# A change to a kernel

A Trainium2 kernel in raw Bass. Each change is traced through the code before it is run; then its result is given, and at the end why.

## The inputs

From the reference program:

~~~python
D_MODEL = 1024
BATCH = 1
SEQ = 256
DEPTH = 2
DEC_BATCH = 8
DEC_SEQ = 8
PAST_LEN = 2048
PAGE_SIZE = 128
N_EVEN = (DEPTH + 1) // 2
N_ODD = DEPTH // 2
RET_HEADS = 4
RET_DK = D_MODEL // 8
RET_DV = D_MODEL // 8
ML_HEADS = 4
ML_DK = D_MODEL // 8
ML_DV = D_MODEL // 8
ML_CONV = 4
HG_HEADS = 8
HG_DK = D_MODEL // 8
HG_DV = D_MODEL // 8
D_FF = 2816
N_EXPERTS = 8
TOP_K = 2
D_FF_EXPERT = 2816
RET_CHUNK = 128
ML_CHUNK = 128
HG_CHUNK = 16
ROPE_BASE = 10000.0
EPS = 1e-6
FORGET_BIAS_LO = 3.0
FORGET_BIAS_HI = 6.0
RET_W = RET_HEADS * RET_DV
ML_W = ML_HEADS * ML_DV
HG_W = HG_HEADS * HG_DV
AB_SPLITS = (RET_HEADS * RET_DK, RET_HEADS * RET_DK, RET_W, RET_W,
             ML_HEADS * ML_DK, ML_HEADS * ML_DK, ML_W, ML_W, ML_HEADS, ML_HEADS)
AB_IN = sum(AB_SPLITS)
C_SPLITS = (HG_HEADS * HG_DK, HG_HEADS * HG_DK, HG_W, HG_W)
C_IN = sum(C_SPLITS)
kernel_name = 'hybrid_retnet_mlstm_hgrn2_moe_step'
~~~

The reference program's inputs, by name, type and shape:

~~~text
x_prompt: float32 [1, 256, 1024]
x_sample: float32 [8, 8, 1024]
state_ret: float32 [1, 8, 4, 128, 128]
state_mlstm_c: float32 [1, 8, 4, 128, 128]
state_mlstm_n: float32 [1, 8, 4, 128]
state_mlstm_m: float32 [1, 8, 4]
state_conv: float32 [1, 8, 3, 1024]
state_hgrn: float32 [1, 8, 8, 128, 128]
ln_mix: float32 [2, 1024]
ln_ffn: float32 [2, 1024]
ln_final: float32 [1024]
w_in_ab: float32 [1, 1024, 4104]
b_gates_ab: float32 [1, 8]
conv_w_ab: float32 [1, 4, 1024]
conv_b_ab: float32 [1, 1024]
ret_gn: float32 [1, 512]
ml_gn: float32 [1, 512]
w_out_ab: float32 [1, 1024, 1024]
w_in_c: float32 [1, 1024, 4096]
hg_lower: float32 [2, 1024]
hg_gn: float32 [1, 1024]
w_out_c: float32 [1, 1024, 1024]
w_ffn_gate: float32 [1, 1024, 2816]
w_ffn_up: float32 [1, 1024, 2816]
w_ffn_down: float32 [1, 2816, 1024]
w_router: float32 [1, 1024, 8]
b_router: float32 [1, 8]
w_moe_gate: float32 [1, 8, 1024, 2816]
w_moe_up: float32 [1, 8, 1024, 2816]
w_moe_down: float32 [1, 8, 2816, 1024]
~~~

## The kernel

This version passes the check below. Parts that the changes do not touch are left out, as marked.

~~~python
import math
from contextlib import ExitStack
import numpy as np
import concourse.bass as bass
from concourse import mybir
F32 = mybir.dt.float32
I32 = mybir.dt.int32
F32R = mybir.dt.float32r
ALU = mybir.AluOpType
ACT = mybir.ActivationFunctionType
AX = mybir.AxisListType
P = 128
D = 1024
KD = D // P
# ... lines 15 to 21 left out
DH = 128
# ... lines 23 to 31 left out
FC = 256
NFC = FF // FC
UNIT = 2048
DSTAGE = 2
DSPLIT = 2
NST = 3
CH = 1024
CHW = [1024, 1024, 768]
NCH = 3
NUNIT = 35
SLOT_OF = [int(s) for s in "01230123012301230123012301230120312"]
STAGE_OF = [int(s) for s in "01234560123456012345601234560123456"]
NSPLIT = 4
NSTAGE = 7
CAP = 128
NBLOCK = 3 * NE
NZERO = 12
BIG = 1024.0
GAMMA = [1.0 - 2.0 ** (-5.0 - h) for h in range(H4)]
GROUP = {"rq": 0, "rk": 1, "rv": 2, "rg": 3, "mq": 4, "mk": 5, "mv": 6, "mo": 7}
AB_STEPS = [(w.rstrip("0123456789"), int("0" + w.lstrip("abcdefghijklmnopqrstuvwxyz_"))) for w in """
    rq gates rk rope0 rope1 columns rv score0 score1 mq0 mq1 along weigh0 mq2 along weigh1 conv0 center0 conv1
    silu0 mq3 along state0 wh wl wh state1 conv2 wl score2 conv3 silu1 mk0 mk1 silu2 wh silu3 score3 weigh2 mk2
    along weigh3 silu4 wl state2 conv4 mv0 conv5 mk3 along state3 conv6 wh silu5 shift4 wh mv1 wl silu6 mv2 mv3
    conv7 center1 silu7 wl mv4 score4 mv5 mo0 weigh4 wh shift5 mo1 along state4 wl score5 wh center2 wl mo2
    finish4 weigh5 finish5 center3 center4 conv_out rg0 along state5 center5 var0 root0 shift6 score6 mo3 weigh6
    mix0 mix1 wh mix2 gate0 wl wh wl rg1 shift7 finish6 score7 mix3 gate1 rg2 along state6 rg3 along weigh7
    center6 finish7 state7 center7 mix4 wh gate2 gate3 n_out mix5 wl
""".split()]
C_GROUP = {"f": 2, "q": 0, "g": 6}
C_STEPS = [(w.rstrip("0123456789"), int("0" + w.lstrip("abcdefghijklmnopqrstuvwxyz_"))) for w in """
    f0 wh wl wh ms f1 forget0 f2 wh f3 ln0 wl forget1 forget2 forget3 q0 q1 wh wl scan0 q2 q3 f4 xa0 da1 f5 xa1
    pa0 wh wl la0 da2 la1 pa1 xa2 wl da3 pa2 xa3 rt f6 la2 f7 wh pa3 da4 da5 xa4 la3 la4 xa5 pa4 forget4 wl da6
    q4 forget5 sig1 pa5 forget6 la5 q5 xa6 la6 wh pa6 forget7 ln1 da7 scan1 xa7 q6 q7 wl la7 pa7 silu1 end0
    xend0 kend0 v0 xb0 v1 pb0 wh db1 wh xb1 wl lb0 turn0 lb1 v2 la8 v3 db2 pb1 v4 wl wh xb2 wl out0 v5 v6 pb2
# ... lines 67 to 74 stand in the diff
for _name, _width in (("ident", P), ("ones", P), ("inv_d", P), ("eps", 1), ("pick", 16), ("center", P),
                      ("cos", NT), ("sin", NT), ("decay", H4 * 320), ("qdec", H4 * SMP), ("kdec", 3 * H4),
                      ("mmask", 192), ("reset", NT), ("minrow", NT), ("level", 7 * P),
                      ("bmask", NB), ("hmask", NB // 2), ("rowbase", 3 * NE), ("tri", P), ("tie", 64), ("slot", CAP)):
    CONST[_name] = (_at, _width)
    _at += _width
NCONST = _at
NFIRST = CONST["pick"][0]
PRM = {}
_at = 0
for _name, _rows in (("ln_mix", 16), ("ln_ffn", 16), ("conv_w", 32), ("conv_b", 8),
                     ("ret_gn", 4), ("ml_gn", 4), ("hg_lower", 16), ("hg_gn", 8)):
    PRM[_name] = _at
    _at += _rows
NPRM = _at
def constants():
    c = np.zeros((P, NCONST), np.float32)
    def put(name, value):
        a, w = CONST[name]
        value = np.asarray(value, np.float64).reshape(len(value), w)
        c[:len(value), a:a + w] = value.astype(np.float32)
    p = np.arange(P)
    put("ident", np.eye(P))
    put("ones", np.ones((P, P)))
    put("inv_d", np.full((P, P), 1.0 / D))
    pick = np.zeros((P, 16))
    pick[:, KD - 1] = 1.0 / DH
    put("pick", pick)
    put("center", np.eye(P) - 1.0 / DH)
    half = DH // 2
    inv = (10000.0 ** (-(np.arange(half, dtype=np.float32) / np.float32(half)).astype(np.float64))).astype(np.float32)
    pos = np.concatenate([np.arange(TP), PAST + np.tile(np.arange(TS), NB)]).astype(np.float32)
    ang = (pos[None, :] * inv[:, None]).astype(np.float32).astype(np.float64)
    put("cos", np.concatenate([np.cos(ang), np.cos(ang)]))
    put("sin", np.concatenate([np.sin(ang), -np.sin(ang)]))
    scale = DH ** -0.5
# ... lines 111 to 116 left out
    for h, g in enumerate(GAMMA):
        decay[:, h, :TP] = np.where(t >= s, g ** np.maximum(t - s, 0), 0) * scale
        decay[:SMP, h, TP:] = np.where(same, g ** np.maximum(t8 - s8, 0), 0) * scale
        qdec[:, h, :] = (g ** (np.arange(SMP) % TS + 1.0))[None, :] * scale
# ... lines 121 to 149 left out
def trunk_kernel(nc, A, O):
    with ExitStack() as ctx:
# ... lines 152 to 154 left out
        def S(name):
            if name not in sems:
                sems[name] = ctx.enter_context(nc.semaphore(name))
            return sems[name]
# ... lines 159 to 164 left out
        AT_RING, AT_HT, AT_ARENA = 0, RING, RING + KD * NT
# ... lines 166 to 209 left out
        HEADS = ((0, 1, 2, 3, 4, 5), (6, 7))
        SQH = {"hn0": [region(NT * u, NT) for u in range(KD)],
               "hn1": [region(5120 + NT * u, NT) for u in range(KD)]}
# ... lines 213 to 216 left out
        OH = region(0, KD, NT)
# ... lines 218 to 228 left out
        HH = parts("h_hi", AT_HT, KD, NT)
        HL_A, HL_C, HL_O = parts("h_lo_a", AT_ARENA + 22064, KD, NT), parts("h_lo_c", AT_ARENA + 15616, KD, NT), \
# ... lines 231 to 241 left out
        WH = [parts(f"w_hi_{i}", at, UNIT) for i, at in enumerate(SLOT_AT)]
        WL = [parts(f"w_lo_{i}", at + UNIT, UNIT) for i, at in enumerate(SLOT_AT)]
# ... lines 244 to 317 left out
        RTOK = sb("RTOK", [P, 3])
# ... lines 319 to 360 left out
        def after_fill(eng, name):
            kind, n = ticket[name]
            eng.wait_ge(filled[kind], n + 1)
        def after_empty(eng, name):
            kind, n = ticket[name]
            eng.wait_ge(emptied[kind], n + 1)
# ... lines 367 to 378 left out
        def _(pe):
            mm = nc.tensor.matmul
            part = {"act": "act", "dve": "dve", "tile": "act"}
            def open_bank(kind, ahead=0):
                kind = part[kind]
# ... lines 384 to 389 left out
            def close_bank(kind, ins, name):
                kind = part[kind]
# ... lines 392 to 508 left out
            def head_variances(tag, g):
                b = open_bank("act")
                for n, u in enumerate(HEADS[g]):
                    if tag == "hn0":
                        after_empty(pe, ("cen", u))
                    else:
                        pe.wait_ge(S("hn1_squares"), u + 1)
                    ins = mm(b[0:KD, 0:NT], C("pick")[:, KD - 1 - n:2 * KD - 1 - n], SQH[tag][u],
                             start=(n == 0), stop=(n == len(HEADS[g]) - 1))
                close_bank("act", ins, (tag, "var", g))
            def head_scale(tag, u):
                g = 0 if u in HEADS[0] else 1
                pe.wait_ge(S(tag + "_scales"), g + 1)
                b = open_bank("dve" if g == 0 else "act")
                ins = mm(b[:, 0:NT], spread_row(HEADS[g].index(u)), rows[:, g, :], start=True, stop=True)
                close_bank("dve" if g == 0 else "act", ins, (tag, "scale", u))
# ... lines 525 to 547 left out
            HA = (HH, HL_A)
# ... lines 549 to 586 left out
            def state_prompt(layer, u):
# ... lines 588 to 597 left out
                close_bank("act", ins, ("sp", layer, u))
# ... lines 599 to 645 left out
            def piece_along(piece):
                if open_tile:
                    tile, after = open_tile.pop()
                    woven(tile, piece)
                    after()
# ... lines 651 to 653 left out
            for n, (name, u) in enumerate(AB_STEPS):
# ... lines 655 to 697 left out
                elif name == "var":
                    head_variances("hn0", u)
# ... lines 700 to 708 left out
            head_variances("hn0", 1)
            def projection_out(kind, src, tag, heads):
# ... lines 711 to 713 left out
                for k in range(KD):
                    if k == HEADS[1][0]:
                        for u in HEADS[1]:
# ... lines 717 to 733 left out
            part.update(act="tail_act", dve="tail_dve")
# ... lines 735 to 763 left out
            HC = (HH, HL_C)
# ... lines 765 to 783 left out
            def level_scores(s, j):
                L = LV[s][j % 2]
                pe.wait_ge(S(f"level_mul{s}"), 8 - j)
                if j == 7:
# ... lines 788 to 790 left out
                    close_bank("dve", ins, ("lv", s, j))
                    return
                for h in range(0, 4, 2):
# ... lines 794 to 799 left out
                    close_bank("dve", ins, ("lv", s, j, h) if h == 0 or j < 3 else ("lv", s, j))
                if j < 3:
# ... lines 802 to 804 left out
                    close_bank("dve", ins, ("lv", s, j))
            part.update(tile="tail_dve")
            for n, (name, u) in enumerate(C_STEPS):
                if name in C_GROUP:
                    key = ("c", C_GROUP[name] + u // 4, u % 4 // 2)
                    tile = tile_parts(need_unit(*key), u % 2 * P, HC, "tile", ("c", name, u), KD,
                                      "n2_h" if (name, u) == ("f", 0) else None)
                    def tile_done(key=key, name=("c", name, u)):
                        if name[2] % 2:
                            used_unit(key, "dve", name)
                    if with_next(C_STEPS, n, ("out",)):
                        open_tile.append((tile, tile_done))
                    else:
                        for _ in tile:
                            pass
                        tile_done()
                elif name == "varc":
                    head_variances("hn1", u)
                elif name == "mixc":
                    head_scale("hn1", u)
                elif name == "ms":
                    add(KD - 2)
                    add(KD - 1)
                elif name == "rt":
                    token_roots("n2")
                elif name == "v":
                    key = ("c", 4 + u // 6, u // 3 % 2)
                    token_block(need_unit(*key), HC, key, ("V", 1, u // 6), u % 3)
                elif name in ("la", "lb"):
                    if u == 0:
                        same_scores("ab".index(name[1]))
                    else:
                        level_scores("ab".index(name[1]), 8 - u)
                elif name == "turn":
                    pe.wait_ge(S("hgrn_kend"), u // 4 + 1)
                    turn_keys(1, u)
                elif name == "out":
                    after_empty(pe, (("V", 1, u // 4), u % 4 // 2, 2))
                    piece_along(outputs(1, u, PH[:, u, :], lambda: after_empty(pe, ("lv", u // 4, 0)), Q[:, u, TP:NT]))
                elif name == "state":
# ... lines 845 to 851 stand in the diff
            for k in range(KD):
                if k == 4:
                    add(KD - 2)
                    add(KD - 1)
                pe.wait_ge(S("n3_value"), k + 1)
                ins = mm(b[0:NE, 0:NT], wrt[:, k, :], U_R[:, k, :], start=(k == 0), stop=(k == KD - 1))
                if k < CREDIT:
                    ins.then_inc(S("unit_used"), 1)
            close_bank("dve", ins, "logit_rows")
            token_roots("n3")
            pe.wait_ge(S("logits_ready"), 1)
            b = open_bank("dve")
            for i, (t0, tn) in enumerate(BLK):
                ins = nc.tensor.transpose(b[0:tn, i * NE:(i + 1) * NE], LGT[:, t0:t0 + tn], ident[0:NE, 0:NE])
            close_bank("dve", ins, "logits")
            for i, (t0, tn) in enumerate(BLK):
                for g in range(2):
                    b = open_bank("act")
                    for k in range(4):
                        ins = nc.tensor.transpose(b[0:tn, k * P:(k + 1) * P], U_R[:, 4 * g + k, t0:t0 + tn], ident)
                    close_bank("act", ins, ("hn", i, g))
            pe.wait_ge(S("chosen"), 1)
            b = open_bank("dve")
            for i, (t0, tn) in enumerate(BLK):
                for j in range(i):
                    mm(b[0:tn, i * NE:(i + 1) * NE], ones[:, 0:tn], SELM[:, j, :], start=(j == 0), stop=False)
                mm(b[0:tn, i * NE:(i + 1) * NE], C("tri")[0:tn, 0:tn], SELM[0:tn, i, :], start=(i == 0), stop=True)
            for i, (t0, tn) in enumerate(BLK):
                ins = mm(b[:, 3 * NE:4 * NE], ones[0:tn, :], SELM[0:tn, i, :], start=(i == 0), stop=(i == 2))
            close_bank("dve", ins, "ranks")
            after_empty(pe, "ranks")
            after_empty(pe, ("hn", 2, 1))
            def spread():
                for g in range(2):
                    for m in range(4):
# ... lines 887 to 908 left out
            def expert_round(it, last):
                def gate_or_up(kind, c, q):
# ... lines 911 to 918 left out
                    wh, wl = [w[SLOT_OF[p]][:, 0:unit_size(p)].rearrange("p (k n) -> p k n", n=CHW[c]) for w in (WH, WL)]
                    for j in range(2):
                        k = 2 * q + j
                        for g, at in bank_columns(c):
                            out = banks[(0 if kind == "g" else 2) + g][:, 0:at.stop - at.start]
                            ins = product3(out, (XGH[:, k, :], XGL[:, k, :]), (wh[:, j, at], wl[:, j, at]),
# ... lines 925 to 932 left out
                def down(c, r):
# ... lines 934 to 939 left out
                    wh, wl = [w[SLOT_OF[p]][:, :].rearrange("p (j n) -> p j n", n=D) for w in (WH, WL)]
                    for j in range(2):
                        ff = slice(AT_AT[c] + (2 * r + j) * P, AT_AT[c] + (2 * r + j + 1) * P)
                        for g in range(2):
                            at = slice(g * 512, (g + 1) * 512)
                            ins = product3(banks[4 + g][:, :], (ATH[:, ff], ATL[:, ff]), (wh[:, j, at], wl[:, j, at]),
# ... lines 946 to 977 left out
        def _(sp):
            x_p = A["x_prompt"][0].rearrange("(i p) d -> p i d", p=P)
            x_s = A["x_sample"].rearrange("b t d -> (b t) d")
            sp.dma_start(XN[:, 0:2, :], x_p).then_inc(S("x_in"), 16)
            sp.dma_start(XN[0:SMP, 2, :], x_s).then_inc(S("x_in"), 16)
            def load_dense(n):
                if n >= DSTAGE:
                    sp.wait_ge(S("dense_split"), n - DSTAGE + 1)
# ... lines 986 to 988 left out
                if key == "ffn":
                    at = slice(c * FC + half * P, c * FC + half * P + P)
                    sp.dma_start(v[:, :, 0:P], w_fg[:, :, at]).then_inc(sem, 16)
                    sp.dma_start(v[:, :, P:2 * P], w_fu[:, :, at]).then_inc(sem, 16)
                elif key == "fd":
                    src = w_fd[:, half * (FT // 2):(half + 1) * (FT // 2), c * P:(c + 1) * P]
                    sp.dma_start(v[:, 0:5, :], src[:, 0:5, :]).then_inc(sem, 16)
                    sp.dma_start(v[:, 5:11, :], src[:, 5:11, :]).then_inc(sem, 16)
                elif key == "ab" and c in WIDE:
                    for k in range(4 * half, 4 * half + 4, 2):
                        src = w_ab[:, k:k + 2, c * 512:(c + 1) * 512]
                        sp.dma_start(v[:, k - 4 * half:k - 4 * half + 2, :], src).then_inc(sem, 16)
                else:
                    at = slice(c * 512 + half * 256, c * 512 + (half + 1) * 256)
                    src = {"ab": w_ab, "oab": w_oab, "c": w_c, "oc": w_oc}[key][:, :, at]
                    sp.dma_start(v[:, 0:4, :], src[:, 0:4, :]).then_inc(sem, 16)
                    sp.dma_start(v[:, 4:8, :], src[:, 4:8, :]).then_inc(sem, 16)
            for n in range(NDENSE):
                load_dense(n)
                piece = n - place[("ffn", 2, 0)]
                if 0 <= piece < NZERO:
                    sp.wait_ge(S("zero"), 1)
                    flat = XD[CAP:(NBLOCK + 1) * CAP, :].rearrange("(p b) (r d) -> p (b r) d", p=P, d=256)
                    size = 4 * NBLOCK // NZERO
                    sp.dma_start(flat[:, piece * size:(piece + 1) * size, :], ZERO[:, :].unsqueeze(1).to_broadcast(
# ... lines 1014 to 1017 left out
            def load_unit(e, p):
# ... lines 1019 to 1021 left out
                if kind == "d":
                    v = stage.rearrange("p (j n) -> p j n", n=D)
                    for j in range(2):
                        k = c * CH // P + 2 * q + j
                        src = wd[:, bass.ds(e, 1), k:k + 1, :].rearrange("p o k n -> p (o k) n")
                        sp.dma_start(v[:, j:j + 1, :], src).then_inc(sem, 16)
                else:
                    n = CHW[c]
                    v = stage[:, 0:2 * n].rearrange("p (k n) -> p k n", n=n)
                    for j in range(2):
# ... lines 1032 to 1034 left out
                        sp.dma_start(v[:, j:j + 1, :], src).then_inc(sem, 16)
            def load_expert(e, done):
                for p in range(NU):
                    before = p - distance(STAGE_OF, p)
                    if done is not None:
                        sp.wait_ge(S("unit_split"), done + (before + 1))
                    elif before >= 0:
                        sp.wait_ge(S("unit_split"), before + 1)
                    load_unit(e, p)
            for i in range(NST):
                sp.wait_ge(S(f"state_out_{i}"), 16 * len(range(i, KD, NST)) * 2)
            after_fill(sp, ("oc", KD - 1))
            load_expert(0, None)
            sp.wait_ge(S("rounds_known"), 1)
            rounds = sp.value_load(NIT[0:1, 0:1], min_val=NE, max_val=3 * NE)
            final = sp.value_load(NIT[0:1, 1:2], min_val=NE - 1, max_val=3 * NE - 1)
            sp.wait_ge(S("rows_sent"), 16 * 6)
            with sp.Fori(1, rounds) as it:
                e = it & (NE - 1)
                sp.compute_val(e)
                sp.wait_ge(S("xg_full"), it * 2)
                sp.dma_start(XS, XDN[:, bass.ds(it, 1), :].rearrange("p o d -> p (o d)")).then_inc(S("xs_in"), 16)
                load_expert(e, it * NU)
            sp.wait_ge(S("rows_written"), rounds * 16 + 16 * NZERO)
            sp.dma_start(FETCH[:, 0:2], XD[0:P, 0:2]).then_inc(S("second_written"), 16)
            sp.wait_ge(S("xg_full"), rounds * 2)
            sp.wait_ge(S("unit_split"), final * NU + turn_of[("d", 1, 3)])
            gain = A["ln_final"].rearrange("(o d) -> o d", o=1).to_broadcast([P, D])
            sp.dma_start(GAIN, gain).then_inc(S("gain_in"), 16)
            y_p = O["y_prompt"][0].rearrange("(i p) d -> p i d", p=P)
            y_s = O["y_sample"].rearrange("b t d -> (b t) d")
            for i in range(3):
                sp.wait_ge(S("y_rows"), i + 1)
                if i < 2:
                    sp.dma_start(y_p[:, i:i + 1, :], YN[:, i:i + 1, :]).then_inc(S("y_out"), 16)
                else:
                    sp.dma_start(y_s, YN[0:SMP, 2, :]).then_inc(S("y_out"), 16)
            sp.wait_ge(S("y_out"), 48)
        @block.scalar
        def _(act):
# ... lines 1075 to 1080 left out
            def take(name):
                after_fill(act, name)
# ... lines 1083 to 1100 left out
            def split_dense():
# ... lines 1102 to 1107 left out
                fn(unit_flat(n, DWH), unit_flat(n, DST), ACT.Copy).then_inc(S("dense_hi"), 1)
            def high_of(tag, src, k, hi):
                act.wait_ge(S(tag + "_value"), k + 1)
                fn(hi[:, k, :], src[:, k, :], ACT.Copy).then_inc(S(tag + "_hi"), 1)
            def high(tag, src):
                for k in range(KD):
                    high_of(tag, src, k, HH)
# ... lines 1115 to 1131 left out
            fn(RS[:, :], RS[:, :], ACT.Sqrt, scale=1.0 / D, bias=C("eps")).then_inc(S("token_roots"), 1)
            free(fn(prm[:, :], take("prm")[:, 0:NPRM], ACT.Copy))
# ... lines 1134 to 1137 left out
            fn(CARRY.rearrange("p k n -> p (k n)"), b[:, 0:192], ACT.Copy)
            free(fn(NS0, b[:, 192:224], ACT.Copy))
            split_dense()
            act.wait_ge(S("wgate_in"), 16)
            fn(WGH[:, :, :], wgate[:, :, :], ACT.Copy).then_inc(S("wgate_hi"), 1)
# ... lines 1143 to 1149 left out
            def conv_in(k):
# ... lines 1151 to 1155 left out
                fn(seqs[:, :, 0:3], CARRY[:, k, :].rearrange("p (b j) -> p b j", j=3), ACT.Copy)
                b = take(("ab", 4 + k // 4, k % 4))
                fn(row[:, 3:SX], b[:, 0:TP], ACT.Copy)
                free(fn(seqs[:, :, 3:3 + TS], b[:, TP:NT].rearrange("p (b t) -> p b t", t=TS), ACT.Copy))
            def gate_rows():
# ... lines 1161 to 1165 left out
                n = step(fn(L_R, T_R, ACT.Exp, scale=-1.0))
                act.wait_ge(act_step, n)
                fn(L_R, L_R, ACT.Ln, bias=1.0).then_inc(S("gate_ln"), 1)
                act.wait_ge(S("gate_exps_in"), 1)
                fn(wprow[0:H4, :], wprow[0:H4, :], ACT.Exp).then_inc(S("gate_exps"), 1)
                fn(WE_R, WE_R, ACT.Exp).then_inc(S("gate_exps"), 1)
            def columns():
                b = take("cols")
                for i, (t0, tn) in enumerate(BLK):
                    ins = fn(SRC[0:tn, i].rearrange("p r h -> p (r h)"), b[0:tn, 8 * i:8 * i + 8], ACT.Copy)
                free(ins)
            def conv_rows():
                for g in range(2):
                    free(fn(CO[:, g * 512:(g + 1) * 512], take(("conv_out", g))[0:27, :], ACT.Copy))
                after_empty(act, ("conv_out", 1))
                act.dma_start(O["conv_p"][0, 0], CO[0:3, :]).then_inc(S("stores"), 16)
                act.dma_start(O["conv_s"][0].rearrange("b j c -> (b j) c"), CO[3:27, :]).then_inc(S("stores"), 16)
            def keys(layer, u, scale):
                b = take(("kn", layer, u))
                for i, (t0, tn) in enumerate(BLK):
                    dst, src = KN[0:tn, u % 2, i, :], b[0:tn, i * P:(i + 1) * P]
                    ins = fn(dst, src, ACT.Copy) if scale is None else fn(dst, src, ACT.Copy, scale=scale(i, tn))
                free(ins)
            def prompt_state(layer, u):
                b = take(("sp", layer, u))
                if u + 8 * layer >= 2:
                    act.wait_ge(S(f"sp_stored_{u % 2}"), 16 * ((u + 8 * layer) // 2))
                ins = fn(SPO[:, u % 2, :], b[:, 0:DH], ACT.Copy)
                if layer == 0 and u >= H4:
                    ins = fn(NRAW[:, u - H4, :], b[:, DH:DH + 9], ACT.Copy)
                free(ins)
                out = O["hg_p"] if layer else O["ret_p"] if u < H4 else O["mc_p"]
                after_empty(act, ("sp", layer, u))
                act.dma_start(out[0, 0, u if layer else u % H4], SPO[:, u % 2, :]).then_inc(S(f"sp_stored_{u % 2}"), 16)
            kdec = C("kdec").rearrange("p (i h) -> p i h", h=H4)
# ... lines 1201 to 1211 stand in the diff
                free(fn(SQH["hn0"][u], b[:, 0:NT], ACT.Square))
            def shift(u):
                b = take(("em", u))
                if u >= H4 + 2:
                    after_empty(act, ("den", u - 2))
                free(fn(EM[:, u % 2, :], b[:, 0:NT], ACT.Exp, scale=-1.0))
                after_empty(act, ("bc", u))
                h = u - H4
                fn(WB[:, 0:TP], WB[:, 0:TP], ACT.Exp, bias=SRC[:, 0, 0, h:h + 1])
                fn(WB[:, TP:384], WB[:, TP:384], ACT.Exp, bias=SRC[:, 1, 0, h:h + 1])
                fn(WB[0:SMP, 384:448], WB[0:SMP, 384:448], ACT.Exp,
                   bias=SRC[0:SMP, 2, 0, h:h + 1]).then_inc(S("w_exp"), 1)
            for name, u in AB_STEPS:
                if name in ("rq", "rk"):
                    split_dense()
                    for h in range(4):
                        if h == 3:
                            split_dense()
                        free(fn((Q, K)[GROUP[name]][:, h, :], take(("ab", GROUP[name], h))[:, 0:NT], ACT.Copy))
                elif name == "rv":
                    split_dense()
                    split_dense()
                elif name in ("mq", "mk", "mo", "rg"):
                    if name in ("mq", "mk"):
                        conv_in(4 * (GROUP[name] - 4) + u)
                    elif name == "mo":
                        free(fn(G[:, H4 + u, :], take(("ab", 7, u))[:, 0:NT], ACT.Sigmoid))
                    else:
                        free(fn(G[:, u, :], take(("ab", 3, u))[:, 0:NT], ACT.Silu))
                elif name == "wh":
                    split_dense()
                elif name == "gates":
                    gate_rows()
                elif name == "columns":
                    columns()
# ... lines 1247 to 1250 left out
                elif name == "score":
                    if u >= 2:
                        after_fill(act, ("ss", 0, u - 2, 1))
# ... lines 1254 to 1265 left out
                elif name == "n_out":
                    free(fn(NTO[:, :], take("n_out")[0:36, 0:P], ACT.Copy))
# ... lines 1268 to 1282 left out
            after_fill(act, ("ab", 3, 3))
            mixed("hn0", "mix0", OR, lambda u: act.wait_ge(S("gated0"), u + 1) if u < H4 else
                  after_empty(act, ("hn0", "scale", u)))
# ... lines 1286 to 1289 left out
            for f in range(FT + 1):
                if f > 0:
                    after_empty(act, ("fu", f - 1))
                    fn(FTH[:, f - 1, :], SG[:, (f - 1) % NSG, :], ACT.Copy).then_inc(S("ff_hi"), 1)
# ... lines 1294 to 1297 left out
            for k in range(KD):
# ... lines 1299 to 1301 left out
                high_of("n2", U_C, k, HH)
# ... lines 1303 to 1308 left out
            for name, u in C_STEPS:
# ... lines 1310 to 1314 left out
                        fn(Q[:, u, :], Q[:, u, :], ACT.Silu).then_inc(S("q_silu"), 1)
                elif name == "rt":
                    b = take(("n2", "rt"))
                    fn(RTOK[:, 0:2], b[:, 0:2], ACT.Copy)
                    free(fn(RTOK[0:SMP, 2:3], b[0:SMP, 2:3], ACT.Copy))
                elif name == "wh":
                    split_dense()
                elif name == "sig":
                    after_empty(act, ("c", "f", 7))
                    fn(K[:, 4:8, :], K[:, 4:8, :], ACT.Sigmoid).then_inc(S("f_sigmoid"), 1)
                elif name == "ln":
                    act.wait_ge(S("hgrn_k"), 4 * u + 4)
                    fn(LV[u][1][:, :, :], LV[u][1][:, :, :], ACT.Ln).then_inc(S("forget_ln"), 1)
                elif name == "silu":
                    after_empty(act, ("c", "q", 7))
                    fn(Q[:, 4:8, :], Q[:, 4:8, :], ACT.Silu).then_inc(S("q_silu"), 1)
                elif name == "silug":
                    after_empty(act, ("c", "g", 4 * u + 3))
                    at = slice(4 * u, 4 * u + 4)
                    fn(GC[:, at, :], GC[:, at, :], ACT.Silu).then_inc(S("g_silu"), 1)
                elif name in ("xa", "xb"):
                    level_exps("ab".index(name[1]), 7 - u)
                elif name == "xend":
                    act.wait_ge(S("end_diff"), u + 1)
                    at = slice(4 * u, 4 * u + 4)
                    fn(LV[u][1][:, :, :], LV[u][1][:, :, :], ACT.Exp).then_inc(S("end_exp"), 1)
                    fn(ES[:, at, :], CUM[:, at, TP:NT], ACT.Exp).then_inc(S("end_exp"), 1)
                elif name == "turn":
                    if u >= 2:
                        after_fill(act, ("ss", 1, u - 2, 1))
                    keys(1, u, None)
                elif name == "out":
                    free(fn(OH[:, u, :], take(("num", 1, u))[:, 0:NT], ACT.Copy))
                elif name == "sq":
                    after_empty(act, ("num", 1, u))
# ... lines 1350 to 1355 stand in the diff
            mixed("hn1", "mix1", OH, lambda u: after_empty(act, ("hn1", "scale", u)))
            projected_out("oc", "n3")
            root("n3")
            b = take(("n3", "rt"))
            fn(RTOK[:, 0:2], b[:, 0:2], ACT.Copy)
            free(fn(RTOK[0:SMP, 2:3], b[0:SMP, 2:3], ACT.Copy))
            after_empty(act, ("n3", "rt"))
            for i, (t0, tn) in enumerate(BLK):
                for g in range(2):
                    free(fn(HN[0:tn, i, g * 512:(g + 1) * 512], take(("hn", i, g))[0:tn, :], ACT.Copy,
                            scale=RTOK[0:tn, i:i + 1]))
            act.wait_ge(S("router_diff"), 1)
            fn(GATE[:, :, :], GATE[:, :, :], ACT.Exp).then_inc(S("router_exp"), 1)
            def split_high(done, p, k):
                s = STAGE_OF[p]
                act.wait_ge(stage_landed[s], k * (32 * stage_uses[s]) + 32 * (STAGE_OF[:p].count(s) + 1))
                act.wait_ge(S("unit_used"), done + (p - distance(SLOT_OF, p) + 1 + CREDIT))
                fn(WH[SLOT_OF[p]][:, 0:unit_size(p)], STAGE[:, s, 0:unit_size(p)], ACT.Copy).then_inc(S("unit_hi"), 1)
            def tokens_high(k, g, first):
                act.wait_ge(S("xg_full"), k + g + 1)
                hi = XGH[:, 4 * g:4 * g + 4, :].rearrange("p k n -> p (k n)")
                fn(hi, banks[first + g][:, :], ACT.Copy).then_inc(S("xg_high"), 1)
            split_high(0, 0, 0)
            split_high(0, 1, 0)
            tokens_high(0, 0, 2)
            split_high(0, 2, 0)
            tokens_high(0, 1, 2)
            for p in range(3, NSPLIT):
                split_high(0, p, 0)
            act.wait_ge(S("rounds_known"), 1)
            rounds = act.value_load(NIT[0:1, 0:1], min_val=NE, max_val=3 * NE)
            final = act.value_load(NIT[0:1, 1:2], min_val=NE - 1, max_val=3 * NE - 1)
            def expert_round(it, last):
                def silu(c):
                    act.wait_ge(S("unit_used"), it * NU + CREDIT + gate_last[c] + 1)
# ... lines 1391 to 1397 left out
                def turned(c):
                    act.wait_ge(S("t_full"), it * NCH + c + 1)
                    for g, at in bank_columns(c):
                        ins = fn(ATH[:, AT_AT[c] + at.start:AT_AT[c] + at.stop], banks[6 + g][:, 0:at.stop - at.start], ACT.Copy)
                    ins.then_inc(S("at_hi"), 1)
                for p in range(NU):
# ... lines 1404 to 1410 left out
                    if p == NU - 1 and last:
# ... lines 1412 to 1414 left out
                        fn(YS[:, 0:512], banks[4][:, :], ACT.Copy).then_inc(S("last_rows"), 1)
                    elif p == NU - 1:
                        act.wait_ge(S("unit_used"), it * NU + CREDIT + NU)
                        act.wait_ge(S("rows_written"), it * 16 + 16 * (NZERO + 1))
                        for g in range(2):
                            ins = fn(YS[:, g * 512:(g + 1) * 512], banks[4 + g][:, :], ACT.Copy)
# ... lines 1421 to 1434 left out
            for i, (t0, tn) in enumerate(BLK):
# ... lines 1436 to 1438 left out
                fn(SS[0:tn, i:i + 1], SS[0:tn, i:i + 1], ACT.Sqrt, scale=1.0 / D, bias=C("eps", tn)).then_inc(
# ... lines 1440 to 1444 left out
        def _(dve):
# ... lines 1446 to 1452 left out
            def take(name):
                after_fill(dve, name)
                kind, n = ticket[name]
                assert kind in ("dve", "tail_dve") or "scale" in name
# ... lines 1457 to 1475 left out
            def low(tag, k, src, lo, hi=HH):
                dve.wait_ge(S(tag + "_hi"), k + 1)
                v.tensor_tensor(lo[:, k, :], src[:, k, :], hi[:, k, :].bitcast(F32), ALU.subtract).then_inc(
                    S(tag + "_h"), 1)
# ... lines 1480 to 1499 left out
            scale = take("n0_scale")
            for k in range(KD + 1):
                if k < KD:
                    ins = v.scalar_tensor_tensor(out=OR[:, k, :], in0=xT[:, k, :], scalar=prow("ln_mix", k),
                                                 in1=scale[:, 0:NT], op0=ALU.mult, op1=ALU.mult)
# ... lines 1505 to 1507 left out
                if k > 0:
                    low("n0", k - 1, OR, HL_A)
# ... lines 1510 to 1561 left out
            def new_states(layer, u, scale):
                slot = ST[:, u % NST]
                dve.wait_ge(S(f"state_in_{layer}_{u % NST}"), 16 * (u // NST + 1))
                for g in range(2):
                    b = take(("ss", layer, u, g))
                    for s in range(4):
                        q = 4 * g + s
                        ins = v.scalar_tensor_tensor(out=slot[:, q, :], in0=slot[:, q, :], scalar=scale(q),
# ... lines 1570 to 1624 left out
            def scaled_head(src, tag, u):
                b = take((tag, "scale", u))
# ... lines 1627 to 1631 left out
            def mlstm_state(u):
                new_states(0, u, lambda q: MDEC[:, u % 2, q:q + 1])
                after_empty(dve, ("sp", 0, u))
# ... lines 1635 to 1640 left out
            for name, u in AB_STEPS:
# ... lines 1642 to 1654 left out
                elif name == "wl":
                    split_dense()
                elif name == "mv":
                    half, i = u // 3, u % 3
                    tn, at = BLK[i][1], 512 + 256 * half
                    free(v.tensor_copy(V[0:tn, i, at:at + 256], take((("V", 0, 1), half, i))[0:tn, 0:256]))
                elif name == "gates":
                    gate_rows()
                elif name == "rope":
                    rope(u)
                elif name == "conv":
                    conv(u)
                elif name == "shift":
                    shift(u)
                elif name == "score":
                    if u >= 2:
                        after_fill(dve, ("num" if u < H4 + 2 else "den", *((0,) if u < H4 + 2 else ()), u - 2))
                    if u < H4:
                        ret_score(u)
                    else:
                        mlstm_score(u)
                elif name == "weigh":
                    weighed(u)
                elif name == "finish":
                    finish(u)
                elif name == "state":
                    if u < H4:
                        new_states(0, u, lambda q: GAMMA[u] ** TS)
                    else:
                        mlstm_state(u)
                elif name == "root":
                    head_reciprocals("hn0", u)
                elif name == "mix":
                    after_empty(dve, ("cen", u))
                    scaled_head(OR, "hn0", u)
                elif name == "gate":
                    after_empty(dve, ("hn0", "scale", u))
                    after_empty(dve, ("ab", 3, u))
# ... lines 1693 to 1704 stand in the diff
                    low(out, u, src, lo)
            def projected_out(kind, tag, row, dst, lo=None, hi=None):
                for k in range(KD):
                    add_to_x((kind, k), k)
                    after_empty(dve, (kind, k))
                    gained(tag, row, k, dst)
                    if k > 0 and lo is not None:
                        low(tag, k - 1, dst, lo, hi)
                    if k % 2:
                        split_dense()
                if lo is not None:
                    low(tag, KD - 1, dst, lo, hi)
                scale_of(tag)
            bound = prm[:, PRM["hg_lower"]:PRM["hg_lower"] + 16].rearrange("p (a b) -> p a b", b=8)
            step(v.tensor_tensor(LBT[:, 2, :], bound[:, 0, :], bound[:, 1, :], ALU.max))
            v.tensor_tensor(LBT[:, 0, :], bound[:, 0, :], LBT[:, 2, :], ALU.subtract)
            v.tensor_tensor(LBT[:, 1, :], bound[:, 1, :], LBT[:, 2, :], ALU.subtract).then_inc(S("lb_max"), 1)
            mix(OR, "hn0", "mix0", HL_A)
            dve.wait_ge(S("lb_exp"), 1)
            step(v.tensor_tensor(LBT[:, 2, :], LBT[:, 0, :], LBT[:, 1, :], ALU.add))
            step(v.reciprocal(LBT[:, 2, :], LBT[:, 2, :]))
            step(v.tensor_tensor(LB, LBT[:, 1, :], LBT[:, 2, :], ALU.mult))
            step(v.tensor_scalar(OMLB, LB, -1.0, 1.0, ALU.mult, ALU.add))
            dve.wait_ge(S("stores"), 16 * 6)
            projected_out("oab", "n1", 0, U_F, HL_F, HH_F)
            for f in range(FT + 1):
                if f < FT:
                    b = take(("fg", f))
                    free(v.tensor_tensor(SG[:, f % NSG, :], b[:, 0:NT], rsq[:, :], ALU.mult))
                if f == FT // 2:
                    v.memset(PH[SMP:P, :, 384:448], 0.0)
                    for i in range(NST):
                        dve.wait_ge(S(f"state_out_{i}"), 16 * len(range(i, KD, NST)))
                if f > 0:
                    dve.wait_ge(S("ff_hi"), f)
# ... lines 1740 to 1746 left out
            for k in range(KD):
# ... lines 1748 to 1754 left out
                if k > 0:
                    low("n2", k - 1, U_C, HL_C)
                split_dense()
            low("n2", KD - 1, U_C, HL_C)
# ... lines 1759 to 1779 left out
            def level_scores(s, j):
                if j == 7:
                    b = take(("lv", s, j))
                    free(v.tensor_copy(PH[:, 4 * s:4 * s + 4, P:TP], b[:, :].rearrange("p (h n) -> p h n", n=P)))
                    return
                after_empty(dve, ("lv", s, j + 1) if j < 6 else ("diag", s, "s"))
                mask = level[:, j, :].bitcast(mybir.dt.uint32).unsqueeze(1).to_broadcast([P, 2, P])
                for h in range(0, 4, 2):
                    b = take(("lv", s, j, h) if h == 0 or j < 3 else ("lv", s, j))
# ... lines 1789 to 1792 left out
                if j < 3:
                    b = take(("lv", s, j))
# ... lines 1795 to 1809 left out
            for name, u in C_STEPS:
                if name in C_GROUP:
                    b = take(("c", name, u))
                    if name == "g" and u < 4:
                        after_fill(dve, ("lv", 0, 0))
                    dst = {"f": K, "q": Q, "g": GC}[name]
                    free(v.tensor_tensor(dst[:, u, :], b[:, 0:NT], rsq[:, :], ALU.mult))
                elif name == "wl":
# ... lines 1818 to 1831 left out
                        ins = v.tensor_tensor_scan(CUM[:, 4 * u + h, :], C("reset"), LV[u][1][:, h, :], 0.0, ALU.mult, ALU.add)
                    step(ins)
                    level_differences(u, 7)
                elif name in ("pa", "pb"):
                    s = "ab".index(name[1])
                    dve.wait_ge(S("q_silu"), 4 + s)
                    level_products(s, 7 - u)
                elif name in ("da", "db"):
                    s = "ab".index(name[1])
                    if u > 1:
                        after_fill(dve, ("lv", s, 9 - u))
                    level_differences(s, 7 - u)
                elif name in ("la", "lb"):
                    s = "ab".index(name[1])
                    if u == 0:
                        same_scores(s)
                    else:
                        level_scores(s, 8 - u)
                elif name == "end":
                    at = slice(4 * u, 4 * u + 4)
                    end = LV[u][1]
                    after_fill(dve, ("lv", u, 1))
                    v.tensor_tensor(end[:, :, 0:TP], CUM[:, at, TP - 1:TP].to_broadcast([P, 4, TP]), CUM[:, at, 0:TP],
                                    ALU.subtract)
                    cs = CUM[:, at, TP:NT].rearrange("p h (b t) -> p h b t", t=TS)
                    v.tensor_tensor(end[:, :, TP:NT].rearrange("p h (b t) -> p h b t", t=TS),
                                    cs[:, :, :, TS - 1:TS].to_broadcast([P, 4, NB, TS]), cs,
                                    ALU.subtract).then_inc(S("end_diff"), 1)
                elif name == "kend":
                    at = slice(4 * u, 4 * u + 4)
                    dve.wait_ge(S("end_exp"), 2 * u + 2)
                    v.tensor_tensor(K[:, at, :], K[:, at, :], LV[u][1][:, :, :], ALU.mult).then_inc(S("hgrn_kend"), 1)
                    v.tensor_tensor(Q[:, at, TP:NT], Q[:, at, TP:NT], ES[:, at, :], ALU.mult).then_inc(S("qe1"), 1)
                elif name == "state":
                    dec = ES[:, u, :].rearrange("p (b t) -> p b t", t=TS)[:, :, TS - 1]
# ... lines 1867 to 1872 stand in the diff
                elif name == "gate":
                    dve.wait_ge(S("hn1_squares"), u + 1)
                    dve.wait_ge(S("g_silu"), u // 4 + 1)
                    v.scalar_tensor_tensor(out=OH[:, u, :], in0=OH[:, u, :], scalar=prow("hg_gn", u), in1=GC[:, u, :],
                                           op0=ALU.mult, op1=ALU.mult).then_inc(S("gated1"), 1)
            after_fill(dve, ("lv", 1, 0))
            mix(OH, "hn1", "mix1", HL_O)
            v.memset(HN[SMP:P, 2, :], 0.0)
            v.memset(ONE[SMP:P, 2, :], 0.0)
            projected_out("oc", "n3", 8, U_R)
            b = take("logit_rows")
            dve.wait_ge(S("router_in"), 32)
            free(v.tensor_tensor(LGT, b[0:NE, 0:NT], rsq[0:NE, :], ALU.mult))
            after_empty(dve, "logit_rows")
            v.tensor_scalar(LGT, LGT, brt[:, 0:1], None, ALU.add).then_inc(S("logits_ready"), 1)
            step(v.memset(LG[:, :, :], 0.0))
            b = take("logits")
            v.tensor_copy(LG[:, 0:2, :], b[:, 0:16].rearrange("p (i e) -> p i e", e=NE))
            free(v.tensor_copy(LG[0:SMP, 2, :], b[0:SMP, 16:24]))
            after_empty(dve, "logits")
            c1 = CMP[:, :, :].rearrange("p i (e f) -> p (i e) f", f=NE)
            c2 = CM2[:, :, :].rearrange("p i (e f) -> p (i e) f", f=NE)
            for i in range(3):
                other = LG[:, i, :].unsqueeze(1).to_broadcast([P, NE, NE])
                me = LG[:, i, :].unsqueeze(2).to_broadcast([P, NE, NE])
                v.tensor_tensor(c1[:, i * NE:(i + 1) * NE, :], other, me, ALU.is_gt)
                v.tensor_tensor(c2[:, i * NE:(i + 1) * NE, :], other, me, ALU.is_equal)
            v.reduce_max(V1[:, :], LG[:, :, :], AX.X)
            step(v.memset(RND[:, :], 0.0))
            step(v.tensor_tensor(CM2[:, :, :], CM2[:, :, :], C("tie").unsqueeze(1).to_broadcast([P, 3, 64]), ALU.mult))
            step(v.tensor_tensor(CMP[:, :, :], CMP[:, :, :], CM2[:, :, :], ALU.add))
            step(v.tensor_reduce(SELM[:, :, :].rearrange("p i e -> p (i e)"), c1, AX.X, ALU.add))
            v.tensor_scalar(SELM[:, :, :], SELM[:, :, :], 1.5, None, ALU.is_lt).then_inc(S("chosen"), 1)
            v.tensor_tensor(GATE[:, :, :], LG[:, :, :], V1[:, :].unsqueeze(2).to_broadcast([P, 3, NE]),
                            ALU.subtract).then_inc(S("router_diff"), 1)
# ... lines 1908 to 2039 left out
        def _(pool):
# ... lines 2041 to 2058 left out
            def spread(layer, u):
                if u >= 1:
                    after_fill(pool, ("ss", layer, u - 1, 1))
# ... lines 2062 to 2100 left out
            after_fill(pool, ("fd", KD - 1))
# ... lines 2102 to 2154 left out
~~~

## The check

Each version is built for the chip and then run in the instruction-level simulator with its race detector on. The run must end, and the outputs must be finite and agree with the reference within bounds. A version can fail by a data race, a semaphore race, a deadlock, NaN or inf, wrong values, a read of memory that it has not written, or a refusal by the build. The simulator fills memory that was never written with NaN and refuses most reads of bytes that still belong to an earlier tile.

## Change 1, to the kernel above

~~~diff
--- before.py
+++ after.py
@@ -67,8 +67,8 @@
     lb2 db3 state0 turn1 v7 xb3 lb3 sq0 v8 wh pb3 out1 wl v9 turn2 db4 out2 sq1 db5 xb4 lb4 state1 v10 state2
     pb4 db6 xb5 g0 lb5 turn3 sq2 xb6 wh v11 pb5 out3 wh wl pb6 sq3 lb6 wl g1 db7 xb7 g2 pb7 g3 lb7 end1 state3
     xend1 wh g4 lb8 kend1 g5 wh wl turn4 turn5 silug0 out4 wl sq4 gate0 out5 sq5 varc0 rootc0 state4 g6 gate1
-    gate2 mixc0 g7 gate3 state5 turn6 turn7 out6 mixc1 mixc2 mixc3 out7 state6 wl sq6 gate4 gate5 mixc4 sq7
-    gate6 mixc5 wh silug1 gate7 state7
+    gate2 mixc0 g7 gate3 state5 silug1 turn6 turn7 out6 mixc1 mixc2 mixc3 sq6 out7 state6 part0 part1 wl gate4
+    gate5 mixc4 sq7 mixc5 part2 part3 varc1 gate6 gate7 rootc1 wh part4 part5 state7
 """.split()]
 CONST = {}
 _at = 0
@@ -845,7 +845,6 @@
                     after_empty(pe, (("V", 1, u // 4), u % 4 // 2, 2))
                     state_prompt(1, u)
                     piece_along(state_samples(1, u))
-            head_variances("hn1", 1)
             add = projection_out("oc", (HH, HL_O), "n3", "hn1")
             pe.wait_ge(S("router_in"), 32)
             b = open_bank("dve")
@@ -1201,11 +1200,13 @@
             def head_roots(tag, g):
                 free(fn(HS[:, g, :], take((tag, "var", g))[0:KD, 0:NT], ACT.Sqrt, bias=C("eps", KD)))
             def mixed(tag, out, src, after):
-                for u in range(KD):
+                for u in (HEADS[1] if tag == "hn1" else range(KD)):
                     if u == 2:
                         head_roots(tag, 1)
-                    after(u)
-                    fn(HH[:, u, :], src[:, u, :], ACT.Copy).then_inc(S(out + "_hi"), 1)
+                    part_high(out, u, src, after)
+            def part_high(out, u, src, after):
+                after(u)
+                fn(HH[:, u, :], src[:, u, :], ACT.Copy).then_inc(S(out + "_hi"), 1)
             def centered(u):
                 b = take(("cen", u))
                 fn(OR[:, u, :], b[:, 0:NT], ACT.Copy)
@@ -1350,6 +1351,9 @@
                     fn(SQH["hn1"][u], OH[:, u, :], ACT.Square).then_inc(S("hn1_squares"), 1)
                 elif name == "rootc":
                     head_roots("hn1", u)
+                elif name == "part":
+                    after_fill(act, ("c", "g", 7))
+                    part_high("mix1", u, OH, lambda u: after_empty(act, ("hn1", "scale", u)))
                 elif name == "state":
                     prompt_state(1, u)
             after_fill(act, ("c", "g", 7))
@@ -1693,12 +1697,13 @@
                     v.scalar_tensor_tensor(out=OR[:, u, :], in0=OR[:, u, :], scalar=prow("ret_gn", u), in1=G[:, u, :],
                                            op0=ALU.mult, op1=ALU.mult).then_inc(S("gated0"), 1)
             def mix(src, tag, out, lo):
-                for u in range(KD):
+                for u in (HEADS[1] if tag == "hn1" else range(KD)):
                     if u == 2:
                         head_reciprocals(tag, 1)
                     if u in HEADS[1]:
                         if tag == "hn1":
                             dve.wait_ge(S("gated1"), u + 1)
+                            after_empty(dve, ("sp", 1, KD - 1))
                         else:
                             after_empty(dve, ("cen", u))
                         scaled_head(src, tag, u)
@@ -1867,6 +1872,9 @@
                     new_states(1, u, lambda q: dec[:, q:q + 1])
                 elif name == "rootc":
                     head_reciprocals("hn1", u)
+                elif name == "part":
+                    after_fill(dve, ("lv", 1, 0))
+                    low("mix1", u, OH, HL_O)
                 elif name == "mixc":
                     dve.wait_ge(S("gated1"), u + 1)
                     scaled_head(OH, "hn1", u)
~~~

### Trace

1. Hunks in order.
 - `C_STEPS` tail: `silug1` moves before `turn6`, `sq6` before `out7`. `part0`..`part5`, `varc1` and `rootc1` are added. The last `wh` now follows `rootc1`, and `wl` follows `part1`.
 - PE: `head_variances("hn1", 1)` after the loop is removed.
 - ACT: `mixed` covers only heads 6 and 7 for hn1. `part_high` is split out and touches HH and `mix1_hi`.
 - ACT `part` branch: waits for ("c","g",7), then copies OH to HH.
 - DVE `mix`: heads 6 and 7 only, with a new wait on the emptying of ("sp",1,7).
 - DVE `part` branch: waits for the fill of ("lv",1,0), then `low` into HL_O.

2. Names. `part0` parses to ("part", 0). The PE's own dict `part` is a different object, and the printed PE chain has no "part" branch, so PE skips the step. ACT and DVE have one each. `varc1` meets PE's `elif name == "varc"`, and `rootc1` meets existing branches on ACT and DVE. Variance 1, its roots and its reciprocals each run once: `if u == 2` in `mixed` and `mix` is never true over `(6, 7)`.

3. Counting semaphores. `low` waits `S(tag + "_hi"), k + 1`. ACT posts `mix1_hi` in the order 0,1 | 2,3 | 4,5 | 6,7, and DVE lows run in that order, so each count names its head. `hn1_squares`: sq6 still precedes sq7. `gated1`: gate4 and gate5 precede mixc4 (needs 5) and mixc5 (needs 6). gate6 and gate7 precede `mix`, which needs 7 and 8. All close.

4. `silug1` earlier: `after_empty(act, ("c", "g", 7))` needs DVE's g7 step, which precedes gate3 and state5 in the list. DVE does not need ACT's turn6 before g7. gate4 waits `g_silu` 2, posted here. No cycle.

5. `sq6` before `out7`: `after_empty(act, ("num", 1, u))` is met by ACT's own out6. The write goes to `region(5120+NT*u, NT)`, that is 7040..7360. It now lands possibly before PE's out7. Whether other data of out7 lies there depends on layout lines left out. The printed sq0..sq5 already ran before out7 at neighbouring offsets, which shows nothing about this stretch, so it stays an open, small risk.

6. The split of dense units: can `wl` starve? Count C_STEPS: 16 `wh`, 16 `wl`. Before the last `wl` there are 15 `wh` and 15 `wl`, and the sixteenth `wh` comes later in the list. What is the offset at the start? DVE reaches f4, the fifth unit in use order, after only three `wl`. PE needs that unit's low half, so at least two units are low-split before the loop. `DSPLIT = 2`, if it is the ring depth, allows no more, and the highs are then also two. The sixteenth `wl` would therefore need the sixteenth `wh`.

7. Follow that wait. DVE stands at `wl` after part1, waiting for ACT's `wh`, which follows rootc1.
 - ACT before it: part0..part3 need scales 0..3 emptied. DVE's mixc0..mixc3 precede `wl`, so they are.
 - ACT's sq7 needs its own out7.
 - rootc1 needs ("hn1","var",1) from PE.
 - PE before varc1: mixc4 and mixc5, each `open_bank("dve")` with `hn1_scales` at 1. Both can be issued if the tail ring has two banks that DVE has already emptied. DVE has by then taken everything up to state6.
 - varc1 waits `hn1_squares` 7 and 8, from sq6 and sq7, both done.

 So var 1 arrives, rootc1 runs, and `wh` waits on a PE use of an earlier unit, the last being g7's, which is done. DVE goes on. Had `wh` stood after part4 this would lock, since part4 needs mixc4 after `wl`; it stands before. The ring size is in left-out lines, but `level_scores` takes banks for h = 0, h = 2 and a third at j < 3, and each state uses two, so two banks are plausible.

8. The rest of that order. DVE: gate4, gate5, mixc4, mixc5, then part2 and part3, whose highs ACT posted before rootc1. gate6 and gate7 have their squares. DVE's rootc1 follows ACT's. part4 and part5 lows wait for ACT part4 and part5, which wait for mixc4 and mixc5. state7 follows on all. PE's state7 is after varc1 and needs nothing from part. No cycle.

9. ACT bank tickets. PE's act-kind closings now run: num 7, sp 6, var 1, sp 7, then scales 6 and 7 (`open_bank("dve" if g == 0 else "act")`). ACT takes them in the same order: out7, state6, rootc1, state7. But scales 6 and 7 are freed by DVE on ACT's counter. Could DVE's free land before ACT's free of sp 7, so that one count is met by either? Formerly var 1 came after sp 7, and ACT freed it before `hn1_scales` reached 2, which ordered them. Now var 1 precedes sp 7, and that chain no longer orders them. The added `after_empty(dve, ("sp", 1, KD - 1))` sits before `scaled_head` of head 6, so DVE's free follows ACT's. It closes.

10. Does that wait lock? ACT's state7 needs part4 and part5 (done by mixc4, mixc5), PE's sp 7, and a store semaphore. DVE reaches `mix` after state7, past anything ACT needs. No.

11. HH overwritten early: its readers in this phase are the products with `HC = (HH, HL_C)`. The v blocks end at v11 and the last tile is g7. `after_fill(act, ("c", "g", 7))` is met when PE has closed g7, after the v blocks in PE order; the Trainium skill states that matmuls start and complete in program order. projection_out reads HH later. This closes.

12. HL_O overwritten early. Formerly head 0's low ran after state7; now it runs before PE's state7 reads its keys, V and sample operands. HL_O's address is in a left-out line. Eight rows of NT words equal the two four-head buffers of one `LV[u]` set, and the guard named both before and now is the fill of ("lv",1,0). DVE's own kend1, which reads `LV[1][1]`, precedes. That fits an overlay on LV[1], whose last PE reader is that fill, and state7 does not read LV in any printed line. Overlap with another live buffer cannot be shown.

13. OH hazards: sq7 reads head 7 before gate7 rewrites it, held by `hn1_squares` u+1. part u reads head u after its scale is emptied, which is DVE's completed product. Heads 6 and 7 use the same wait in `mixed`. Closed.

14. Weighing. The riskiest new accesses are the early HL_O writes, closed as far as printed by `after_fill(dve, ("lv", 1, 0))`. Next is the shared act counter, closed by the new wait on ("sp",1,7). The crossing of `wl` and `wh` runs through without a cycle. What remains is layout in unseen lines (HL_O, SQH head 6). The forecast is a pass, with a data race the leading alternative.

Verdict before the run: it passes the check (chance of passing: 75 in 100).

### Result

The version passed the check.

## Why change 1 passed

A near version failed with a semaphore race:

~~~text
SemaphoreRace: DVE (I-10209) increments semaphore 115:emptied_by_tail_act from 31 to 32 and is not ordered after Activation (I-8157)'s wait for it >= 31, which can be met by Activation (I-8155) (incremented it to 31) and also by this update: on hardware the wait may pass after either.
~~~

From that version to this one:

~~~diff
--- before.py
+++ after.py
@@ -1704,4 +1704,5 @@
                         if tag == "hn1":
                             dve.wait_ge(S("gated1"), u + 1)
+                            after_empty(dve, ("sp", 1, KD - 1))
                         else:
                             after_empty(dve, ("cen", u))
~~~

The place most easily broken is the emptied counter of the `tail_act` banks. In `prompt_state`, ACT does `free(ins)` and then `after_empty(act, ("sp", layer, u))` before it issues the store from `SPO`. Heads 6 and 7 also open "act" banks in `head_scale`, but DVE frees those, raising the same counter.

In the kernel before the change, PE ran `head_variances("hn1", 1)` after its step loop, so ACT took variance 1 after the last state copy. That ordered ACT's free of ("sp", 1, 7) ahead of the second scales. With `varc1` and `rootc1` moved before `state7`, that chain is gone.

The near version shows the result: DVE's increment from 31 to 32 could meet ACT's wait for 31, which ACT's own increment should meet. Likely the wait is state 7's `after_empty`, and DVE's increment frees head 6's scale bank. The rule: a wait that another increment can meet is a race when that increment is ordered neither after the wait nor after the increments that the wait counted.

`after_empty(dve, ("sp", 1, KD - 1))` stands before `scaled_head`, so DVE raises the counter only after ACT has. Without it, the store could likely start before the copy to `SPO` has finished; not run on a chip.

The trace in hindsight. The forecast was right.

Step 9 decided it: it found that moving variance 1 before sp 7 removes the old order, and that the new wait restores it; the near version's message bears this out. Step 6's counts recheck: 16 `wh` and 16 `wl`, 15 of each before the last `wl`.

Steps 5, 7 and 12 rested on left-out lines: the layout near `SQH["hn1"][6]`, the size of the DVE bank ring, and the address of `HL_O`. The pass settles, for the simulator, that no deadlock or reported overlap arises from them. It does not confirm step 12's guess that `HL_O` overlays `LV[1]`.

To carry over. When a step moves earlier among banks whose emptied counter is raised by two engines, check whether its old place was the only thing ordering their increments, and that a wait orders the other engine's first increment after the earlier free.
